# A change to a kernel

A Trainium2 kernel in Tile. Each change is traced through the code before it is run; then its result is given, and at the end why.

## The inputs

From the reference program:

~~~python
D_MODEL = 1024
BATCH = 1
SEQ = 256
DEPTH = 1
D_POOL = D_MODEL // 2
POOL_WINDOWS = (2, 4, 8, 16)
N_POOL_GROUPS = len(POOL_WINDOWS)
POOL_GROUP_DIM = D_POOL // N_POOL_GROUPS
V_HEAD_DIM = 64
N_HEADS = (D_MODEL // 2) // V_HEAD_DIM
D_ATTN = N_HEADS * V_HEAD_DIM
D_MIX = D_POOL + D_ATTN
QK_NOPE_DIM = 64
QK_ROPE_DIM = 32
QK_DIM = QK_NOPE_DIM + QK_ROPE_DIM
Q_LORA_RANK = D_MODEL // 4
KV_LORA_RANK = D_MODEL // 8
ROPE_THETA = 10000.0
Q_BLOCK = 128
D_IN_PROJ = D_POOL + Q_LORA_RANK + KV_LORA_RANK + QK_ROPE_DIM
N_EXPERTS = 32
TOP_K = 4
D_EXPERT = D_MODEL
SWIGLU_ALPHA = 1.702
SWIGLU_LIMIT = 7.0
MOE_BLOCK = 128
RMS_EPS = 1e-6
HEAD_DIM = 64
N_HEADS_2 = D_MODEL // HEAD_DIM
ML_HEADS = N_HEADS_2 // 4
FOX_HEADS = (N_HEADS_2 - ML_HEADS) // 2
MOBA_HEADS = N_HEADS_2 - ML_HEADS - FOX_HEADS
FOX_W = FOX_HEADS * HEAD_DIM
ML_W = ML_HEADS * HEAD_DIM
MOBA_W = MOBA_HEADS * HEAD_DIM
ML_CHUNK = 64
ML_CONV = 4
MOBA_BLOCK = 256
MOBA_TOPK = 3
ALIBI_MAX = 8.0
def setup_inputs(seed=0):
    out = dict(first_inputs(seed))
    for name, value in second_inputs(seed + 1).items():
        if name != "x":
            out[name + "_2"] = value
    return out
def setup_inputs(seed=0):
    import zlib
    import numpy as np
    out = dict(_drawn_inputs(seed))
    spreads = {}
    factors = {'b_gate_up': 8.0,
     'b_down': 8.0,
     'b_ada_2': 5.238,
     'norm1_g_2': 8.0,
     'norm2_g_2': 8.0,
     'fox_f_bias_2': 8.0,
     'fox_q_g_2': 8.0,
     'fox_k_g_2': 8.0,
     'ml_conv_b_2': 64.0,
     'ml_i_bias_2': 64.0,
     'ml_f_bias_2': 8.0,
     'ml_h_g_2': 53.041,
     'moba_q_g_2': 8.0,
     'moba_k_g_2': 8.0}
    for name, (base, spread) in spreads.items():
        noise = np.random.default_rng([zlib.crc32(name.encode()), seed]).standard_normal(out[name].shape)
        drawn = base * np.exp(spread * noise) if base else spread * noise
        out[name] = __import__('jax').numpy.asarray(drawn.astype(out[name].dtype))
    for name, factor in factors.items():
        out[name] = (out[name] * factor).astype(out[name].dtype)
    return out
~~~

## The kernel

This version passes the check below. Parts that the changes do not touch are left out, as marked.

~~~python
import math
from contextlib import contextmanager
import numpy as np
import concourse.bass as bass
import concourse.tile as tile
from concourse import mybir
from concourse._compat import with_exitstack
F32 = mybir.dt.float32
F32R = mybir.dt.float32r
BF = mybir.dt.bfloat16
I32 = mybir.dt.int32
U32 = mybir.dt.uint32
AF = mybir.ActivationFunctionType
OP = mybir.AluOpType
AX = mybir.AxisListType
PSUM = bass.MemoryType.PSUM
P = 128
T = 256
NT = 2
D = 1024
KD = 8
E = 32
CAP = 64
GRP = 4
OVF = 20
NH = 8
FOX, ML, MOBA = 6, 4, 6
FF = 2816
EPS = 1e-6
NEG = -1.0e30
MAGIC = 12582912.0
TWO_PI = 2.0 * math.pi
RING_W = 2048
KEPT = (0, 1, 2, 3, 4, 5, 8)
SPL = (6, 7, 12)
BIG = (10, 11)
YAT = 9
EXTRA = (14, 15, 16, 17, 18, 19)
VECS = (("g_attn_norm", 8), ("g_q_a", 2), ("g_kv_a", 1), ("g_out_pool", 4), ("g_out_attn", 4), ("g_ffn_norm", 8),
        ("norm1_g_2", 8), ("norm2_g_2", 8), ("ml_conv_w_2", 16), ("ml_conv_b_2", 4), ("c_2", 8), ("ml_h_g_2", 2),
        ("b_ada_2", 48), ("fox_q_g_2", 1), ("fox_k_g_2", 1), ("moba_q_g_2", 1), ("moba_k_g_2", 1),
        ("g_final", 8), ("pool_scale", 4), ("b_pool", 4))
ROWS = ("b_router", "fox_f_bias_2", "ml_i_bias_2", "ml_f_bias_2")
COLS = {}
NVEC = 0
for _n, _c in VECS:
    COLS[_n] = NVEC
    NVEC += _c
def pack(inputs):
    arrays = {k: np.ascontiguousarray(v) for k, v in inputs.items()}
    cols = []
    for name, n in VECS:
        v = arrays.pop(name).reshape(-1)
        if v.size == 64:
            v = np.concatenate([v, v])
        cols.append(v.reshape(n, P).T)
    rows = np.concatenate([arrays.pop(name).reshape(1, -1) for name in ROWS], axis=1)
    cols.append(np.repeat(rows, P, axis=0))
    cols.append(np.ascontiguousarray(arrays.pop("positions").reshape(NT, P).T).view(np.float32))
    arrays["vecs"] = np.ascontiguousarray(np.concatenate(cols, axis=1))
    arrays["w_router"] = np.ascontiguousarray(arrays["w_router"].reshape(KD, P, E).transpose(1, 0, 2))
    bias = arrays["b_gate_up"].reshape(E, 2, 2, 512).transpose(2, 0, 1, 3)
    arrays["bias"] = np.ascontiguousarray(np.repeat(bias[:, None], 2, axis=1).reshape(P, 2, 512))
    def block(name, k, nk, o, n):
        w = arrays[name]
        w = w.reshape(-1, P, w.shape[-1])
        return w[k:k + nk, :, o:o + n].transpose(1, 0, 2)
    moe = np.empty((E, 6, P, 2 * RING_W), np.float32)
    wg, wd = arrays["w_gate_up"].reshape(E, 4, 2, P, 2 * D), arrays["w_down"].reshape(E, 2, 4, P, D)
    moe[:, :4] = wg.transpose(0, 1, 3, 2, 4).reshape(E, 4, P, 4 * D)
    moe[:, 4:] = wd.transpose(0, 1, 3, 2, 4).reshape(E, 2, P, 4 * D)
    rest = [block(*src).reshape(-1) for _, src in specs() if len(src) == 5 and src[0] != "moe"]
    for name in {src[0] for _, src in specs() if len(src) == 5 and src[0] != "moe"} | {"w_gate_up", "w_down"}:
        arrays.pop(name, None)
    arrays["moe"] = moe
    arrays["rest"] = np.concatenate(rest)
    return arrays
def specs():
    out = []
    def add(key, *src):
        out.append((key, src))
    for k, n in W_R:
        add(("w_r", k), "w_in", k, n, 512, 416)
    for k in range(0, KD, 4):
        add(("w_u", k), "w_in", k, 4, 0, 512)
    add("w_q_b", "w_q_b", 0, 2, 0, 768)
    add("w_kv_b", "w_kv_b", 0, 1, 0, 1024)
    nada = [0]
    def ada(n):
        for i in range(nada[0], nada[0] + n):
            o, m, k, j = ADA[i]
            add(("ada", i), "w_ada_2", k, j, o, m)
        nada[0] += n
    for g in HEAD:
        if g == "pool":
            add("w_pool", "w_pool", 0, 4, 0, P)
        elif g == "ada":
            ada(1)
        elif g < 2:
            add(("w_op", g), "w_out", 0, 4, g * 512, 512)
        else:
            add(("w_out", g), "w_out", g, 2, 0, 1024)
    def dn(e):
        n = 2 if e == E - 1 else 4
        for k in range(0, KD, n):
            add(("dn", e, k), "moe", e, 4 + k // 4, k % 4, n)
    for e in range(E):
        for k in range(0, KD, 2):
            add(("gu", e, k), "moe", e, k // 2, 0, 2)
            if (e, k) == BD_AT:
                add(("bd",), "b_down")
        if e and e != OVF + 1:
            dn(e - 1)
        if e in (OVF, E - 1):
            dn(e)
    off = {"fq": (0, 384), "fk": (384, 384), "fv": (768, 390), "mqk": (1158, 512), "mv": (1670, 256),
           "mo": (1926, 264), "bq": (2190, 384), "bk": (2574, 384), "bv": (2958, 384)}
    for g in PROJ:
        if isinstance(g, int):
            ada(g)
            continue
        h = int(g[-1])
        add((g[:-1], h), "w_in_2", 4 * h, 4, *off[g[:-1]])
    for k in range(0, KD, 2):
        add(("wo2", k), "w_out_2", k, 2, 0, 1024)
    ada(4)
    for b in range(FF // 256):
        add(("fg", b), "w_gate_up_2", 0, KD, b * 256, 256)
        add(("fu", b), "w_gate_up_2", 0, KD, FF + b * 256, 256)
        add(("fd", b), "w_down_2", 2 * b, 2, 0, 1024)
    return out
RS = -1.0 / 8192
PROJ = ('fv0', 3, 'fv1', 'mo0', 1, 'mo1', 1, 'fq0', 1, 'fq1', 'fk0', 'fk1', 1, 'mqk0', 1, 2, 'mqk1', 'mv0', 1, 'mv1',
        'bq0', 1, 'bq1', 'bk0', 'bk1', 'bv0', 'bv1')
ADA = [(0, 2048, k, 1) for k in range(8)] + [(2048, 2048, k, 1) for k in range(8)] + [
    (4096, 1024, k, 2) for k in range(0, 8, 2)] + [(5120, 1024, k, 2) for k in range(0, 8, 2)]
HEAD = ('ada', 'ada', 'ada', 'pool', 'ada', 'ada', 'ada', 'ada', 'ada', 0, 1, 4, 6)
W_R = ((0, 2), (2, 2), (4, 4))
WARM = (14, 24)
BD_AT = (1, 6)
MODE = "ddddpppp" "pppppppp" "ddpp" "pppp"
GRPS = (0, 8, 16, 20, 24)
STEPS = (3, 2, 0, 0)
ASTEP = 2
QSTEP = (0, 1)
ADAT = (10, 11, 13, 15, 15, 15, 16, 17, 18, 20, 20, 20, 20)
F1 = 2
HT = 3
W1 = (2, 0, 1, 1, 1, 1, 0, 0, 0)
W2 = (1, 1, 1, 1, 1, 1, 2, 2, 1, 1, 2, 1)
W3 = (2, 1, 2, 0, 1, 2, 2, 1, 2)
LAST = ('gu', 31, 4)
SCAT_AT, TURN_AT = 1, 5
class Net:
    def __init__(self, ctx, tc, a, out):
        self.tc, self.nc, self.a, self.out = tc, tc.nc, a, out
        self.const = ctx.enter_context(tc.tile_pool(name="const", bufs=1))
        self.ringp = ctx.enter_context(tc.tile_pool(name="ring", bufs=1))
        self.uid = 0
        self.space = [None] * 7
        self.phase(F32, 0, 1, 2, 3, 4, 6)
        self.phase(F32R, 5)
        self.slots, self.held_by = sorted(KEPT + SPL + (YAT,)), {}
        self.kept = set(KEPT)
        self.turn = {"s": 0, "b": 0, "c": 0}
        self.ps = ctx.enter_context(tc.tile_pool(name="ps", bufs=4, space=PSUM))
        self.loads, self.tiles = [], {}
        self.issued = 0
    @contextmanager
    def ordered(self, *engines):
        bb = self.nc.cur_bb.bb
        n = len(bb.instructions)
        yield
        last = {}
        info = mybir.DependencyInfo(mybir.DependencyClass.NoSync, mybir.DependencyReason.DATA)
        for i in bb.instructions[n:]:
            if i.engine in engines:
                if i.engine in last:
                    self.tc.add_manual_dep(i, last[i.engine], info, reason="ordered")
                last[i.engine] = i.name
    def nm(self, s):
        self.uid += 1
        return f"{s}_{self.uid}"
    def tl(self, pool, shape, tag, bufs=1, dt=F32):
        return pool.tile(shape, dt, name=self.nm(tag), tag=tag, bufs=bufs)
    def acc(self):
        return self.ps.tile([P, 512], F32, name=self.nm("acc"), tag="acc", bufs=4)
    def tr(self):
        return self.ps.tile([P, 512], F32, name=self.nm("tr"), tag="tr", bufs=4)
    def plan(self, key, src, shape):
        self.loads.append((key, src, shape))
    def pick(self, n):
        free = [g for g in self.slots if self.issued < self.last or g in self.kept]
        if n == 1:
            return free[:1]
        for i, g in enumerate(free):
            if g ^ 1 in free[:i]:
                return [g & ~1, g | 1]
        return []
    def granule(self, g, n=1):
        return self.space[g // 2][:, g % 2 * RING_W:(g % 2 + n) * RING_W]
    def pump(self, upto=None):
        while self.issued < (upto or len(self.loads)):
            key, src, shape = self.loads[self.issued]
            n = 1
            for s in shape[1:]:
                n *= s
            got = self.pick(1 if n <= RING_W else 2)
            if not got:
                return
            for g in got:
                self.slots.remove(g)
            self.held_by[key] = got
            v = self.granule(got[0], len(got))[:shape[0], :n]
            if len(shape) == 3:
                v = v.rearrange("p (a b) -> p a b", a=shape[1])
            self.tc.keep_in_program_order(self.nc.sync.dma_start(v, src))
            self.tiles[key] = v
            self.issued += 1
    def phase(self, dt, *which):
        for i in which:
            self.space[i] = self.ringp.tile([P, RING_W * (1 if i == 6 else 2)], dt, name=self.nm("ring"), tag=f"ring{i}", bufs=1)
    def next_of(self, tag, dt=F32R):
        i = self.turn[tag]
        self.turn[tag] = i + 1
        if tag == "c":
            return self.ringp.tile([P, RING_W], dt, name=self.nm("cols"), tag=f"cols{i % 2}", bufs=1)
        return self.granule((SPL if tag == "s" else BIG)[i % (3 if tag == "s" else 2)])
    def big(self, shape, dt, tag="b"):
        n = 1
        for d in shape[1:]:
            n *= d
        t = self.next_of(tag, dt)[:shape[0], :n]
        return t.rearrange("p (a b) -> p a b", a=shape[1])
    def deepen(self, ep):
        self.phase(F32, 5)
        self.space += [ep.tile([P, 2 * RING_W], F32, name=f"extra{i}") for i in range(len(EXTRA) // 2)]
        self.slots += EXTRA + BIG
        self.pump()
    def chunk(self, key):
        return self.tiles[key]
    def release(self, key):
        self.slots += self.held_by.pop(key)
        self.pump()
    def table(self, i):
        nc = self.nc
        return nc.scalar.add_instruction(mybir.InstLoadActFuncSet(name=nc.get_next_instruction_name(),
                                                                  act_func_set_id=i, ins=[], outs=[]))
    def vcol(self, name, i=0, n=1):
        o = COLS[name] + i
        return self.vt[:, o:o + n]
    def mm(self, out, l, r, start, stop):
        self.nc.tensor.matmul(out, lhsT=l, rhs=r, start=start, stop=stop, skip_group_check=True)
    def mm3(self, out, l, r, start, stop):
        self.mm(out, l[0], r[0], start, False)
        self.mm(out, l[1], r[0], False, False)
        self.mm(out, l[0], r[1], False, stop)
    def pair(self, tag="s"):
        return self.next_of(tag)
# ... lines 260 to 273 left out
    def halves(self, w, t, pool=None):
        n = 1
        for d in w.shape[1:]:
            n *= d
        if pool is None:
            hi, lo = t[:, :n], t[:, RING_W // 2:RING_W // 2 + n]
        else:
            hi, lo = (self.tl(pool, [P, 1024], t, 3, F32R)[:, :n] for t in ("wh", "wl"))
        if len(w.shape) == 3:
            hi, lo = (t.rearrange("p (a b) -> p a b", a=w.shape[1]) for t in (hi, lo))
        return hi, lo
# ... lines 285 to 314 left out
    def meansq(self, dst, src, n, scratch):
        self.nc.scalar.activation(scratch, src, AF.Square, bias=0.0, scale=1.0 / math.sqrt(n), accum_out=dst)
    def warm(self, n):
        p = self.tr()
        for i in range(n):
            self.nc.tensor.transpose(p[:, :P], self.ident, self.ident)
    def rows_T(self, src, nk, k0, tt, hi, lo):
        nc = self.nc
        for g in range(0, nk, 4):
            p = self.tr()
            for j in range(4):
                nc.tensor.transpose(p[:, j * P:(j + 1) * P], src[:, (g + j) * P:(g + j + 1) * P], self.ident)
            t = p.rearrange("p (a b) -> p a b", a=4)
            dh, dl = (d[:, k0 + g:k0 + g + 4, tt * P:(tt + 1) * P] for d in (hi, lo))
            nc.scalar.copy(dh, t)
            nc.vector.tensor_tensor(dl, t, dh, op=OP.subtract)
    def plan_loads(self):
        a, at = self.a, 0
# ... lines 333 to 351 left out
    def constants(self):
        nc, a, c = self.nc, self.a, self.const
        self.eps = c.tile([P, 1], F32, name="eps")
        nc.vector.memset(self.eps, EPS)
        self.table(6)
        self.x = c.tile([P, NT, D], F32, name="x")
# ... lines 358 to 361 left out
        self.vt = c.tile([P, NVEC + 46 + NT], F32, name="vt")
# ... lines 363 to 365 left out
        self.ident = c.tile([P, P], F32, name="ident")
# ... lines 367 to 369 left out
    def constants2(self, hp):
        nc, a, c = self.nc, self.a, self.const
        self.dist = ji = c.tile([P, T], F32, name="ji")
# ... lines 373 to 375 left out
        self.tri = c.tile([P, P], F32, name="tri")
        nc.vector.tensor_scalar(self.tri, ji[:, :P], 0.0, None, op0=OP.is_ge)
        self.stri = c.tile([P, P], F32, name="stri")
        nc.vector.tensor_scalar(self.stri, ji[:, :P], 0.0, None, op0=OP.is_gt)
        self.ones = c.tile([P, P], F32, name="ones")
        nc.vector.memset(self.ones, 1.0)
        self.mask = c.tile([P, T], F32, name="mask")
# ... lines 383 to 385 left out
        self.iota_e = c.tile([P, E], F32, name="iota_e")
        nc.gpsimd.iota(self.iota_e, pattern=[[1, E]], base=0, channel_multiplier=0, allow_small_or_imprecise_dtypes=True)
        self.iota_c = c.tile([P, CAP], F32, name="iota_c")
# ... lines 389 to 391 left out
        self.bgu = c.tile([P, 2, 512], F32R, name="bgu")
        self.selb = c.tile([P, 2, E], F32, name="selb")
    def constants3(self):
        nc = self.nc
        nc.gpsimd.tensor_tensor(self.wrt, self.wrt, self.vcol("g_ffn_norm", 0, KD)[:, :, None].to_broadcast([P, KD, E]),
                                op=OP.mult)
        nc.gpsimd.memset(self.selb, 0.0)
        for q in range(4):
            r = slice(32 * q, 32 * q + 32)
            nc.gpsimd.tensor_copy(self.selb[r, q // 2, :], self.ident[r, r])
# ... lines 402 to 499 left out
    def head(self):
        nc, c = self.nc, self.const
        tl = self.tl
        with self.tc.tile_pool(name="hp", bufs=1, reuse_waits="tile") as hp:
# ... lines 504 to 508 left out
            ET = mybir.EngineType
# ... lines 510 to 524 left out
            H = lambda k, tt: (Hh[:, k, tt * P:(tt + 1) * P], Hl[:, k, tt * P:(tt + 1) * P])
# ... lines 526 to 605 left out
            def scores(h, p):
                self.mm(p[:, 0:P], qT[:, h, 0:P], kT[:, h, 0:P], True, True)
                self.mm(p[:, P:384], qT[:, h, P:T], kT[:, h, :], True, True)
            def finish(h, p, r):
                i = h // 2
                ya = tl(hp, [P, NT, P], "ya", 2)
                nc.vector.tensor_tensor(ya.rearrange("p t (h d) -> p t h d", h=2), p, r, op=OP.mult)
                late.append((i, ya))
            def flush():
                while late:
                    i, ya = late.pop()
                    q = self.tr()
                    for tt in range(NT):
                        nc.tensor.transpose(q[:, tt * P:(tt + 1) * P], ya[:, tt, :], self.ident)
                    nc.scalar.copy(Mh[:, 4 + i, :], q[:, :T])
                    nc.vector.tensor_tensor(Ml[:, 4 + i, :], q[:, :T], Mh[:, 4 + i, :], op=OP.subtract)
                    for tt in range(NT):
                        self.meansq(mq[:, tt, i:i + 1], ya[:, tt, :], 512, scr[:, tt * P:(tt + 1) * P])
            def wsplit(k, n):
                if k < 4:
                    return self.split(self.chunk(("w_op", n))[:, k:k + 2, :], hp, self.vcol("g_out_pool", k, 2))
                w = self.chunk(("w_out", k))[:, :, n * 512:(n + 1) * 512]
                return self.split(w, hp, self.vcol("g_out_attn", k - 4, 2))
            def wmm(p, w, k, tt, k0):
                for j in range(2):
                    l = (Mh[:, k + j, tt * P:(tt + 1) * P], Ml[:, k + j, tt * P:(tt + 1) * P])
                    self.mm3(p, l, (w[0][:, j], w[1][:, j]), k + j == k0, k + j == k0 + 3)
            def wadd(p, r, tt, n):
                d = self.x[:, tt, n * 512:(n + 1) * 512]
                nc.vector.scalar_tensor_tensor(d, p, r[:, tt:tt + 1], d, op0=OP.mult, op1=OP.add)
            def inv(ms, tag):
                r = self.rsqrt_act(hp, ms, tag, NT)
                nc.vector.tensor_scalar(r, r, -0.5, None, op0=OP.mult)
                return r
# ... lines 640 to 750 left out
    def ada_setup(self):
        nc, c = self.nc, self.const
        self.cs = c.tile([P, KD], F32, name="cs")
        v = self.vcol("c_2", 0, KD)
        nc.scalar.activation(self.cs, v, AF.Exp, bias=0.0, scale=-1.0)
        nc.vector.tensor_scalar(self.cs, self.cs, 1.0, None, op0=OP.add)
        nc.vector.reciprocal(self.cs, self.cs)
        nc.vector.tensor_tensor(self.cs, self.cs, v, op=OP.mult)
        self.mod = c.tile([P, 48], F32, name="mod")
        self.adan, self.aacc = 0, None
        self.mr = c.tile([P, 512], F32, name="mr")
# ... lines 762 to 801 left out
    def ada_to(self, n):
        self.ada_step(n - self.adan)
    def ada_finish(self, o, m):
        nc = self.nc
        n = m // 512
        p = self.tr()
        for i in range(4):
            nc.tensor.transpose(p[:, i * P:(i + 1) * P], self.mr[:, i * P:(i + 1) * P], self.ident)
        p = p.rearrange("p (i j x) -> p i j x", i=4, j=4)[:, :, :, 0]
        c = o // P
        d = self.mod[:, c:c + 4 * n].rearrange("p (j i) -> p i j", i=4)
        nc.vector.tensor_tensor(d, p[:, :, :n], self.vcol("b_ada_2", c, 4 * n).rearrange("p (j i) -> p i j", i=4), op=OP.add)
        if n < 4:
            nc.vector.tensor_tensor(d, p[:, :, n:], d, op=OP.add)
    def late_constants(self):
        nc, c = self.nc, self.const
        self.ada_finish(0, 2048)
        self.A1 = c.tile([P, KD], F32, name="A1")
        nc.vector.scalar_tensor_tensor(self.A1, self.mod[:, 8:16], 1.0, self.vcol("norm1_g_2", 0, KD), op0=OP.add,
                                       op1=OP.mult)
        self.qg = c.tile([P, 2], F32, name="qg")
        for i, n in enumerate(("fox", "moba")):
            nc.vector.scalar_tensor_tensor(self.qg[:, i:i + 1], self.vcol(n + "_q_g_2"), 0.125 * RS * RS,
                                           self.vcol(n + "_k_g_2"), op0=OP.mult, op1=OP.mult)
    def rowbc(self, dst, colsl, scale=1.0):
        nc = self.nc
        for n in range(2):
            p = self.tr()
            for j in range(4):
                k = n * 4 + j
                self.mm(p[:, j * P:(j + 1) * P], colsl[:, k:k + 1].to_broadcast([P, P]), self.ident, True, True)
            nc.scalar.activation(dst[:, n * 512:(n + 1) * 512], p, AF.Copy, scale=scale)
    def route_tiles(self, hp):
        tl = self.tl
        self.rt = [tl(self.const, [P, NT, n], t) for n, t in ((E, "lg"), (8, "v8"))]
        self.rt += [tl(hp, [P, NT, 8], "i8", 1, U32), tl(hp, [P, NT, 8], "if8")]
        self.hs = tl(hp, [P, NT, 2], "hs")
        self.hT = [tl(hp, [P, 4, T], "hT")]
        for t, n in (("msf", 1), ("raf", 1), ("rbf", 1), ("rao", NT), ("rbo", NT)):
            tl(hp, [P, n], t, 2)
    def route_setup(self, hp):
        c, tl = self.const, self.tl
        self.hh = self.big([P, NT, D], F32R, "c")
        self.hl = self.big([P, NT, D], F32R, "c")
        self.hT.append(tl(hp, [P, 1024], "wh", 3).rearrange("p (a b) -> p a b", a=4))
        self.lp = self.tr()
        self.G, self.rk, self.sel = (c.tile([P, NT, E], F32, name=n) for n in ("G", "rk", "sel"))
        self.rf = c.tile([P, NT], F32, name="rf")
# ... lines 850 to 863 left out
    def route_split(self, tt, n):
        nc = self.nc
        sl = slice(n * 512, (n + 1) * 512)
        x = self.x[:, tt, sl]
        hi = nc.scalar.copy(self.hh[:, tt, sl], x)
        lo = nc.vector.tensor_tensor(self.hl[:, tt, sl], x, self.hh[:, tt, sl], op=OP.subtract)
        if n:
            self.tc.keep_in_program_order(hi)
            self.tc.keep_in_program_order(lo)
# ... lines 873 to 902 left out
        nv = self.tl(mp, [P, NT], "nv")
        gs = self.tl(mp, [P, NT], "gs")
        keep = self.tc.keep_in_program_order
        keep(nc.vector.tensor_scalar(nv, v8[:, :, 0], -1.0, None, op0=OP.mult))
        for tt in range(NT):
            keep(nc.scalar.activation(ex[:, tt, :], lg[:, tt, :], AF.Exp, bias=nv[:, tt:tt + 1], scale=1.0))
        for tt in range(NT):
            keep(nc.vector.scalar_tensor_tensor(ex[:, tt, :], ex[:, tt, :], 1.0, sel[:, tt, :], op0=OP.mult, op1=OP.mult,
                                                accum_out=gs[:, tt:tt + 1]))
        nc.vector.reciprocal(gs, gs)
        for tt in range(NT):
            nc.vector.tensor_scalar(self.G[:, tt, :], ex[:, tt, :], gs[:, tt:tt + 1], None, op0=OP.mult)
    def counts(self, mp):
        nc = self.nc
        p = self.tr()
        for tt in range(NT):
            self.mm(p[:, 0:E], self.ones, self.sel[:, tt, :], tt == 0, tt == 1)
        cm = self.tl(mp, [P, 1], "cm")
        nc.vector.tensor_reduce(out=cm, in_=p[:, 0:E], axis=AX.X, op=OP.max)
        self.cmax = mp.tile([P, 1], I32, name="cmax")
        nc.vector.tensor_copy(self.cmax, cm)
        self.cnt = mp.tile([P, E], I32, name="cnt")
        nc.vector.tensor_copy(self.cnt, p[:, 0:E])
        self.Go = mp.tile([P, NT, E], F32, name="Go")
        nc.vector.scalar_tensor_tensor(self.Go, self.rk, float(CAP) + 0.5, self.G, op0=OP.is_gt, op1=OP.mult)
    def moe(self):
        nc, c, tl = self.nc, self.const, self.tl
        with self.tc.tile_pool(name="mp", bufs=1, reuse_waits="tile") as mp, \
                self.tc.tile_pool(name="ep", bufs=1, side="right", reuse_waits="tile") as ep:
            self.deepen(ep)
            xg, ST, pend = {}, {}, {}
            PM, PD = {}, {}
            acts, turned = {}, {}
            def select(g):
                e0 = g * GRP
                Pm = tl(mp, [P, NT, GRP, CAP], "Pm", 1, F32R)
                for tt in range(NT):
                    nc.vector.tensor_tensor(Pm[:, tt], self.rk[:, tt, e0:e0 + GRP][:, :, None].to_broadcast([P, GRP, CAP]),
                                            self.iota_c[:, None, :].to_broadcast([P, GRP, CAP]), op=OP.is_equal)
                PM[g] = Pm
                PD[g] = tl(mp, [P, NT, GRP, 2, CAP], "gF", 1)
                for tt in range(NT):
                    for s in range(2):
                        nc.gpsimd.tensor_copy(PD[g][:, tt, :, s], Pm[:, tt])
            def scale(g):
                rg = tl(mp, [P, 512], "rg")[:, :GRP * CAP]
                p = self.tr()
                for tt in range(NT):
                    self.mm(p[:, :256], self.rf[:, tt:tt + 1].to_broadcast([P, P]),
                            PM[g][:, tt].rearrange("p a b -> p (a b)").bitcast(F32), tt == 0, tt == 1)
                nc.scalar.copy(rg, p[:, :256])
                return rg
            def part(g, p, k, i):
                src = (self.hh, self.hl)[i]
                for j in range(2):
                    for tt in range(NT):
                        self.mm(p[:, j * 256:(j + 1) * 256], src[:, tt, (k + j) * P:(k + j + 1) * P],
                                PM[g][:, tt].rearrange("p a b -> p (a b)"), i + j + tt == 0, i == 1 and tt == 1)
            def evac(g, p, k, rg):
                x = tl(mp, [P, 2, GRP * CAP], "xg", 4)
                for j in range(2):
                    nc.vector.scalar_tensor_tensor(x[:, j, :], p[:, j * 256:(j + 1) * 256], self.vcol("g_ffn_norm", k + j), rg,
                                                   op0=OP.mult, op1=OP.mult)
                xg[g, k] = x
            def gather(g, rg, k):
                p = self.tr()
                part(g, p, k, 0)
                part(g, p, k, 1)
                evac(g, p, k, rg)
            def gather_first():
                select(0)
                self.route_split(1, 1)
                ps = [self.tr(), self.tr(), self.acc(), self.acc()]
                for k in range(0, KD, 2):
                    part(0, ps[k // 2], k, 0)
                rg = scale(0)
                for k in range(0, KD, 2):
                    part(0, ps[k // 2], k, 1)
                    evac(0, ps[k // 2], k, rg)
                self.gate_values(mp)
            def scat_T(g):
                s_ = tl(mp, [P, GRP, T], "ST", 1, F32R)
                Pd = PD.pop(g)
                for e in range(0, GRP, 2):
                    p = self.tr()
                    for j in range(2):
                        for tt in range(NT):
                            nc.tensor.transpose(p[:, j * T + tt * P:j * T + (tt + 1) * P],
                                                Pd[:, tt, e + j].rearrange("p a b -> p (a b)"), self.ident)
                    nc.vector.tensor_copy(s_[:, e:e + 2, :], p.rearrange("p (a b) -> p a b", a=2))
                ST[g] = s_
            def gate_up(e, rg, hooks):
                g, i = divmod(e, GRP)
                pg, pu = self.acc(), self.acc()
                sb = tl(mp, [P, 2, CAP], "sb", 2, F32R)
                nc.gpsimd.tensor_copy(sb, self.selb[:, :, e:e + 1].to_broadcast([P, 2, CAP]))
                for h, d in enumerate((pg, pu)):
                    self.mm(d, sb.rearrange("p a b -> p (a b)"), self.bgu[:, h, :], True, False)
                for k in range(KD):
                    w = self.chunk(("gu", e, k - k % 2))[:, k % 2]
                    for d, o in ((pg, 0), (pu, 1024)):
                        for s in range(2):
                            nc.tensor.matmul(d[64 * s:64 * s + 64, :], lhsT=xg[g, k - k % 2][:, k % 2, i * CAP:(i + 1) * CAP],
                                             rhs=w[:, o + s * 512:o + (s + 1) * 512], start=False, stop=k == KD - 1,
                                             skip_group_check=True)
                    if k % 2:
                        self.release(("gu", e, k - 1))
                    if rg is not None and k % 2:
                        gather(g + 1, rg, k - 1)
                    if k in hooks:
                        hooks[k]()
                acts[e] = self.swiglu(mp, pg, pu)
            def turn(e):
                act = acts.pop(e)
                p = self.tr()
                for j in range(4):
                    nc.tensor.transpose(p[:, j * P:(j + 1) * P], act[:, j * P:(j + 1) * P], self.ident)
                aT = turned[e] = tl(mp, [P, 4, P], "aT", 1)
                nc.scalar.activation(aT.rearrange("p a b -> p (a b)"), p, AF.Copy, scale=0.5)
                if e == E - 1:
                    self.tc.keep_in_program_order(self.table(6))
            def down(e):
                aT = turned.pop(e)
                pd = self.tr()
                n = 2 if e == E - 1 else 4
                for k in range(KD):
                    w = self.chunk(("dn", e, k - k % n))
                    for s in range(2):
                        nc.tensor.matmul(pd[64 * s:64 * s + 64, :], lhsT=aT[:, k % 4, (k // 4) * 64:(k // 4) * 64 + 64],
                                         rhs=w[:, k % n, s * 512:(s + 1) * 512], start=k == 0, stop=k == KD - 1,
                                         skip_group_check=True)
                    if k % n == n - 1:
                        self.release(("dn", e, k + 1 - n))
                yh, yl = tl(mp, [P, 512], "ys", 1, F32R), tl(mp, [P, 512], "yl", 1, F32R)
                i = nc.scalar.copy(yh, pd)
                j = nc.vector.tensor_tensor(yl, pd, yh, op=OP.subtract)
                if e == E - 1:
                    keep = self.tc.keep_in_program_order
                    keep(i)
                    keep(j)
                    self.phase(F32R, 3, 5, 6)
                    w = self.chunk(("fv", 0))
                    self.pre = [(w[:, 2 * q:2 * q + 2, :], *self.halves(w[:, 2 * q:2 * q + 2, :], self.pair("bs"[q])))
                                for q in range(2)]
                    for w, hi, lo in self.pre:
                        keep(nc.scalar.copy(hi, w))
                pend[e] = yh, yl
            def scatter(e):
                g, i = divmod(e, GRP)
                ys = pend.pop(e)
                for tt in range(NT):
                    for s in range(2):
                        p = self.tr()
                        for j in range(2):
                            ins = nc.tensor.matmul(p, lhsT=ST[g][64 * s:64 * s + 64, i, tt * P:(tt + 1) * P],
                                                   rhs=ys[j][64 * s:64 * s + 64, :], start=j == 0, stop=j == 1)
                            self.tc.keep_in_program_order(ins)
                        d = self.x[:, tt, s * 512:(s + 1) * 512]
                        ins = nc.vector.scalar_tensor_tensor(d, p, self.G[:, tt, e:e + 1], d, op0=OP.mult, op1=OP.add)
                        if e == E - 1:
                            self.tc.keep_in_program_order(ins)
            def b_down():
                GT = tl(mp, [E, T], "Pm")
                p = self.tr()
                for tt in range(NT):
                    nc.tensor.transpose(p[:E, tt * P:(tt + 1) * P], self.G[:, tt, :], self.ident)
                nc.vector.tensor_copy(GT, p[:E, :T])
                for tt in range(NT):
                    for n in range(2):
                        p = self.tr()
                        i = nc.tensor.matmul(p, lhsT=GT[:, tt * P:(tt + 1) * P], rhs=self.chunk(("bd",))[:, n * 512:(n + 1) * 512], start=True,
                                             stop=True)
                        self.tc.keep_in_program_order(i)
                        d = self.x[:, tt, n * 512:(n + 1) * 512]
                        nc.vector.tensor_tensor(d, p, d, op=OP.add)
                self.release(("bd",))
            gather_first()
            rg = None
            for e in range(E):
                hooks = {}
                if e - 2 in pend:
                    hooks[SCAT_AT] = lambda e=e: scatter(e - 2)
                if e - 1 in acts:
                    hooks[TURN_AT] = lambda e=e: turn(e - 1)
                gate_up(e, rg, hooks)
                rg = None
                if e - 1 in turned:
                    down(e - 1)
                if e == 0:
                    self.counts(mp)
                    self.late_constants()
                if e % GRP == 1 and e // GRP not in ST:
                    scat_T(e // GRP)
                if e == 1:
                    b_down()
                if e % GRP == GRP - 2 and e // GRP + 1 < E // GRP:
                    select(e // GRP + 1)
                    rg = scale(e // GRP + 1)
                if e in (OVF, E - 1):
                    turn(e)
                    scatter(e - 1)
                    if e // GRP not in ST:
                        scat_T(e // GRP)
                    down(e)
                if e == OVF:
                    scatter(e)
                    self.overflow(mp)
                if e == E - 3:
                    self.gF = tl(mp, [P, D], "gF")
                    self.rowbc(self.gF, self.vcol("g_final", 0, KD))
            self.y = self.granule(YAT).rearrange("p (a b) -> p a b", a=NT)
            self.s = self.const.tile([P, NT, 4], F32, name="sz")
            scr = tl(mp, [P, D], "gc", 1, BF)
            def sums(tt, h):
                x, y, s = self.x, self.y, self.s[:, tt]
                sl = slice(h * 512, (h + 1) * 512)
                (nc.vector if tt else nc.gpsimd).tensor_tensor(y[:, tt, sl], x[:, tt, sl], self.gF[:, sl], op=OP.mult)
                if tt and h:
                    nc.vector.tensor_tensor_reduce(out=scr[:, sl], in0=x[:, tt, sl], in1=x[:, tt, sl], scale=1.0 / D,
                                                   scalar=0.0, op0=OP.mult, op1=OP.add, accum_out=s[:, h:h + 1])
                else:
                    self.meansq(s[:, h:h + 1], x[:, tt, sl], D, scr[:, sl])
                self.meansq(s[:, 2 + h:3 + h], y[:, tt, sl], D, scr[:, sl])
            scatter(E - 1)
            for tt in range(NT):
                for h in range(2):
                    sums(tt, h)
    def swiglu(self, mp, pg, pu):
        nc = self.nc
        gc = mp.tile([P, 512], F32, name=self.nm("gc"), tag="gc", bufs=1)
        sg = mp.tile([P, 512], F32, name=self.nm("sg"), tag="sg", bufs=1)
        uc = mp.tile([P, 512], F32, name=self.nm("uc"), tag="uc", bufs=1)
        nc.vector.tensor_scalar(gc, pg, 7.0, None, op0=OP.min)
        nc.scalar.activation(sg, gc, AF.Tanh, scale=0.851)
        nc.vector.tensor_scalar(uc, pu, 7.0, -7.0, op0=OP.min, op1=OP.max)
        nc.vector.scalar_tensor_tensor(uc, uc, 1.0, gc, op0=OP.add, op1=OP.mult)
        nc.vector.scalar_tensor_tensor(sg, sg, 1.0, uc, op0=OP.add, op1=OP.mult)
        return sg
    def overflow(self, mp):
        nc, tc, a = self.nc, self.tc, self.a
        wm = a["moe"]
        bg = a["b_gate_up"].rearrange("l e n -> (l e) n")
        def piece(src):
            w = mp.tile([P, 512], F32, name=self.nm("ow"), tag="Pm", bufs=1)
            nc.sync.dma_start(w, src)
            return w
        def expert(e, tt, hT):
            pd = [self.acc(), self.acc()]
            for n in range(2):
                ps = [self.acc(), self.acc()]
                for k in range(KD):
                    for i in range(2):
                        c = i * 1024 + n * 512
                        o = k % 2 * 2048 + c
                        w = piece(wm[bass.ds(e, 1), k // 2, :, o:o + 512].rearrange("o p n -> p (o n)"))
                        self.mm(ps[i], hT[:, k, :], w, k == 0, k == KD - 1)
                gu = []
                for i in range(2):
                    c = i * 1024 + n * 512
                    b = mp.tile([P, 512], F32, name=self.nm("ob"), tag=("rg", "ys")[i], bufs=1)
                    nc.sync.dma_start(b, bg[bass.ds(e, 1), c:c + 512].to_broadcast([P, 512]))
                    nc.vector.tensor_tensor(b, ps[i], b, op=OP.add)
                    gu.append(b)
                act = self.swiglu(mp, gu[0], gu[1])
                p = self.tr()
                for j in range(4):
                    nc.tensor.transpose(p[:, j * P:(j + 1) * P], act[:, j * P:(j + 1) * P], self.ident)
                aT = mp.tile([P, 4, P], F32, name=self.nm("oT"), tag="aT", bufs=1)
                nc.scalar.activation(aT.rearrange("p a b -> p (a b)"), p, AF.Copy, scale=0.5)
                for k in range(4):
                    for i in range(2):
                        c = k * 1024 + i * 512
                        w = piece(wm[bass.ds(e, 1), 4 + n, :, c:c + 512].rearrange("o p n -> p (o n)"))
                        self.mm(pd[i], aT[:, k, :], w, n + k == 0, n == 1 and k == 3)
            for i in range(2):
                d = self.x[:, tt, i * 512:(i + 1) * 512]
                nc.vector.scalar_tensor_tensor(d, pd[i], self.Go[:, tt, bass.ds(e, 1)], d, op0=OP.mult, op1=OP.add)
        m = nc.values_load(self.cmax[0:1, 0:1], min_val=0, max_val=T)
        with tc.If(m > CAP):
            for tt in range(NT):
                hT = self.tl(mp, [P, KD, P], "gF", 1)
                for g in range(0, KD, 4):
                    h = self.tl(mp, [P, 512], "ys", 1)
                    sl = slice(g * P, g * P + 512)
                    nc.vector.tensor_tensor(h, self.hh[:, tt, sl], self.hl[:, tt, sl], op=OP.add)
                    nc.vector.tensor_scalar(h, h, self.rf[:, tt:tt + 1], None, op0=OP.mult)
                    p = self.tr()
                    for j in range(4):
                        nc.tensor.transpose(p[:, j * P:(j + 1) * P], h[:, j * P:(j + 1) * P], self.ident)
                    nc.vector.tensor_tensor(hT[:, g:g + 4, :], p.rearrange("p (a b) -> p a b", a=4),
                                            self.vcol("g_ffn_norm", g, 4)[:, :, None].to_broadcast([P, 4, P]), op=OP.mult)
                with tc.For_i(0, E, 1) as e:
                    n = nc.values_load(self.cnt[0:1, bass.ds(e, 1)], min_val=0, max_val=T)
                    with tc.If(n > CAP):
                        expert(e, tt, hT)
    def rsqrt_neg2(self, pool, v, n, tag):
        nc = self.nc
        r = self.tl(pool, [P, n], "ra" + tag)
        t = self.tl(pool, [P, n], "rb" + tag)
        nc.scalar.activation(r, v, AF.Ln, bias=0.0, scale=1.0)
        nc.scalar.activation(r, r, AF.Exp, bias=0.0, scale=-0.5)
        nc.vector.tensor_tensor(t, r, r, op=OP.mult)
        nc.vector.tensor_tensor(t, t, v, op=OP.mult)
        nc.vector.scalar_tensor_tensor(t, t, 3.0, r, op0=OP.subtract, op1=OP.mult)
        return t
    def row_scale(self, bp, r):
        nc = self.nc
        p = self.tr()
        for tt in range(NT):
            i = nc.tensor.matmul(p[:, tt * P:(tt + 1) * P], lhsT=r[:, tt:tt + 1].to_broadcast([P, P]), rhs=self.ident,
                                 start=True, stop=True)
            self.tc.keep_in_program_order(i)
        t = self.tl(bp, [P, T], "rw")
        nc.scalar.activation(t, p[:, :T], AF.Copy, scale=-0.5)
        return t
    def columns(self, x):
        ps = []
        for k in range(0, KD, 2):
            p = self.acc().rearrange("p (a b) -> p a b", a=2)
            for j in range(2):
                for tt in range(NT):
                    self.nc.tensor.transpose(p[:, j, tt * P:(tt + 1) * P], x[:, tt, (k + j) * P:(k + j + 1) * P], self.ident)
            ps.append(p)
        return ps
    def modulate(self, bp, ps, Xh, Xl, A, sh, r, then=None):
        nc = self.nc
        for k in range(0, KD, 2):
            t = self.tl(bp, [P, 2, T], "ht", 2)
            for j in range(2):
                c = k + j
                nc.vector.scalar_tensor_tensor(t[:, j], ps[k // 2][:, j], A[:, c:c + 1], r, op0=OP.mult, op1=OP.mult)
                nc.scalar.activation(Xh[:, c, :], t[:, j], AF.Identity, bias=sh[:, c:c + 1], scale=1.0)
                nc.vector.scalar_tensor_tensor(Xl[:, c, :], t[:, j], sh[:, c:c + 1], Xh[:, c, :], op0=OP.add, op1=OP.subtract)
            if then and k == 0:
                then()
    def block2(self):
        nc, x, tl = self.nc, self.x, self.tl
        with self.tc.tile_pool(name="bp", bufs=1, reuse_waits="tile") as bp:
            s, y = self.s, self.y
            v = tl(bp, [P, NT, 2], "vz")
            self.adat = iter(ADAT + (20,) * 20)
            self.g1 = []
            ps = self.columns(y)
            self.ada_to(next(self.adat))
            nc.vector.tensor_tensor(v, s[:, :, 0:4:2], s[:, :, 1:4:2], op=OP.add)
            nc.vector.tensor_scalar(v[:, :, 0], v[:, :, 0], EPS, None, op0=OP.add)
            nc.vector.scalar_tensor_tensor(v[:, :, 1], v[:, :, 0], EPS, v[:, :, 1], op0=OP.mult, op1=OP.add)
            r = self.rsqrt_neg2(bp, v.rearrange("p a b -> p (a b)"), 2 * NT, "z").rearrange("p (a b) -> p a b", a=NT)
            low = lambda w, hi, lo: self.tc.keep_in_program_order(nc.vector.tensor_tensor(lo, w, hi, op=OP.subtract))
            low(*self.pre[0])
            rw = self.row_scale(bp, r[:, :, 1])
            self.ada_to(next(self.adat))
            r1 = tl(bp, [P, NT], "r1")
            nc.vector.tensor_scalar(r1, r[:, :, 0], -0.5, None, op0=OP.mult)
            Xh = self.big([P, KD, T], F32R, "c")
            Xl = self.big([P, KD, T], F32R, "c")
            self.modulate(bp, ps, Xh, Xl, self.A1, self.mod[:, 0:8], rw, lambda: low(*self.pre[1]))
            self.pre = [t[1:] for t in self.pre]
            def rescale():
                for tt in range(NT):
                    i = nc.scalar.activation(x[:, tt, :], y[:, tt, :], AF.Copy, scale=r1[:, tt:tt + 1])
                    self.tc.keep_in_program_order(i)
            g2 = self.tl(bp, [P, D], "g2")
            self.mixer(bp, Xh, Xl, g2, rescale)
            Xh = self.big([P, KD, T], F32R, "c")
            Xl = self.big([P, KD, T], F32R, "c")
            A2 = self.tl(bp, [P, KD], "A2")
            nc.vector.scalar_tensor_tensor(A2, self.mod[:, 32:40], 1.0, self.vcol("norm2_g_2", 0, KD), op0=OP.add,
                                           op1=OP.mult)
            scr = tl(bp, [P, D], "scr", 1, BF)
            s = tl(bp, [P, NT, 2], "vy")
            v = tl(bp, [P, NT], "vx")
            for tt in range(NT):
                for h in range(2):
                    self.meansq(s[:, tt, h:h + 1], x[:, tt, h * 512:(h + 1) * 512], D, scr[:, :512])
            ps = self.columns(x)
            self.ada_to(22)
            nc.vector.scalar_tensor_tensor(v, s[:, :, 0], EPS, s[:, :, 1], op0=OP.add, op1=OP.add)
            rw = self.row_scale(bp, self.rsqrt_neg2(bp, v, NT, "y"))
            self.ada_to(24)
            self.modulate(bp, ps, Xh, Xl, A2, self.mod[:, 24:32], rw)
            self.ffn(bp, Xh, Xl, g2)
    def mixer(self, bp, Xh, Xl, g2, rescale):
        nc, x = self.nc, self.x
        def tl(shape, tag, bufs=1, dt=F32):
            return self.tl(bp, shape, tag, bufs, dt)
        def proj(name, n, p):
            for h in range(2):
                w = self.chunk((name, h))
                for q in range(2):
                    s = self.pre.pop(0) if self.pre else self.split(w[:, 2 * q:2 * q + 2, :])
                    for kk in range(2):
                        k = 4 * h + 2 * q + kk
                        for tt in range(NT):
                            l = (Xh[:, k, tt * P:(tt + 1) * P], Xl[:, k, tt * P:(tt + 1) * P])
                            self.mm3(p[tt][:, :n], l, (s[0][:, kk, :], s[1][:, kk, :]), k == 0, k == KD - 1)
                    if q:
                        self.release((name, h))
                    yield
        def xs(name, n):
            p = [self.acc(), self.acc()]
            for _ in proj(name, n, p):
                pass
            return p
        def take(gen, n):
            for _ in range(n):
                next(gen, None)
        def heads(p, out, gain):
# ... lines 1311 to 1320 left out
            def transposed():
                for tt in range(NT):
                    q = self.tr()
                    for j in range(3):
                        nc.tensor.transpose(q[:, j * P:(j + 1) * P], sq[:, tt, j * P:(j + 1) * P], self.ident)
                    qv = q[:, :384].rearrange("p (a b) -> p a b", a=3)
                    if gain is None:
                        nc.scalar.copy(out[:, :, tt * P:(tt + 1) * P], qv)
                    else:
                        nc.scalar.activation(out[:, :, tt * P:(tt + 1) * P], qv, AF.Copy, scale=gain)
# ... lines 1331 to 1333 left out
        def to_Y(k, y, gain=None):
            p = self.tr()
            for tt in range(NT):
                nc.tensor.transpose(p[:, tt * P:(tt + 1) * P], y[:, tt, :], self.ident)
            if gain is not None:
                t = tl([P, T], "yt", 2)
                nc.vector.tensor_scalar(t, p[:, :T], gain, None, op0=OP.mult)
            else:
                t = p[:, :T]
            nc.scalar.copy(Yh[:, k, :], t)
            nc.vector.tensor_tensor(Yl[:, k, :], t, Yh[:, k, :], op=OP.subtract)
# ... lines 1345 to 1352 left out
        def p_fv():
            p = xs("fv", 390)
            for tt in range(NT):
                nc.scalar.copy(fv[:, tt, :], p[tt][:, :384])
                nc.vector.tensor_tensor(z[:, tt, 0:6], p[tt][:, 384:390], self.rv[:, 32:38], op=OP.add)
        def p_mo():
            p = xs("mo", 264)
            for tt in range(NT):
                nc.scalar.activation(mo[:, tt, :], p[tt][:, 8:264], AF.Tanh, scale=0.5)
                nc.vector.tensor_tensor(it[:, tt, :], p[tt][:, 0:4], self.rv[:, 38:42], op=OP.add)
                nc.vector.tensor_tensor(z[:, tt, 6:10], p[tt][:, 4:8], self.rv[:, 42:46], op=OP.add)
# ... lines 1364 to 1399 left out
        def qkmm(p, qT, kT, pr, b, last):
            q, k = qT[b:b + 64, pr], kT[b:b + 64, pr]
            self.mm(p[:, 0:P], q[:, 0:P], k[:, 0:P], True, last)
            self.mm(p[:, P:384], q[:, P:T], k, False, last)
        def add_row(p, i, start):
            self.mm(p[:, 0:384], sel[:, i:i + 1].to_broadcast([20, P]), rT, start, True)
        def fin(k0):
            def f(h, p):
                k = k0 + h // 2
                nc.scalar.copy(Yh[:, k, :], p)
                nc.vector.tensor_tensor(Yl[:, k, :], p, Yh[:, k, :], op=OP.subtract)
            return f
# ... lines 1412 to 1415 left out
        def fox(point):
            def scores(h, p):
                qkmm(p, qT0, kT0, h // 2, (h % 2) * 64, False)
                add_row(p, h, False)
            self.attention(bp, FOX, scores, lambda h: self.mask, lambda h, kt: fv[:, kt, h * 64:(h + 1) * 64], 1.0, fin(0),
                           self.tr, point, True)
# ... lines 1422 to 1512 left out
        def moba(point):
            self.attention(bp, MOBA, lambda h, p: qkmm(p, qT1, kT1, h // 2, (h % 2) * 64, True), lambda h: al[0][:, h, :],
                           lambda h, kt: bv[:, kt, h * 64:(h + 1) * 64], 1.0, fin(5), self.tr, point, True)
        def fill1():
            yield from conv()
            p = [self.acc(), self.acc()]
            yield from proj("mv", 256, p)
            for tt in range(NT):
                nc.scalar.copy(mv[:, tt, :], p[tt][:, :256])
        def fill2():
            t = None
            for name, dst, gain in (("bq", qT1, self.qg[:, 1:2]), ("bk", kT1, None), ("bv", None, None)):
                p = [self.acc(), self.acc()]
                for i, _ in enumerate(proj(name, 384, p)):
                    if i == HT and t:
                        t()
                    yield
                if dst is not None:
                    t = heads(p, dst, gain)
            for tt in range(NT):
                nc.scalar.copy(bv[:, tt, :], p[tt][:, :384])
        al = []
        def slopes(n):
            if not al:
                al.append(tl([P, MOBA, T], "al"))
            for h in range(n, n + 2):
                i = nc.vector.scalar_tensor_tensor(al[0][:, h, :], self.dist, 2.0 ** (-8.0 * (h + 1) / MOBA), self.mask,
                                                   op0=OP.mult, op1=OP.add)
                self.tc.keep_in_program_order(i)
# ... lines 1542 to 1544 left out
            def prepare(k):
                ws[k] = self.split(self.chunk(("wo2", k - k % 2))[:, k % 2, :])
            def early(q):
                w = self.chunk(("fg", 0))
                self.pre.append(self.split(w[:, 4 * q:4 * q + 4, :], pin=True))
            def part(k, tt, n, last):
                l = (Yh[:, k, tt * P:(tt + 1) * P], Yl[:, k, tt * P:(tt + 1) * P])
                self.mm3(po[tt][n], l, [t[:, n * 512:(n + 1) * 512] for t in ws[k]], k == 0, last)
            def add(tt, n):
                d = self.x[:, tt, n * 512:(n + 1) * 512]
                t = tl([P, 512], "sq", 2)
                keep = self.tc.keep_in_program_order
                keep(nc.vector.tensor_tensor(t, po[tt][n], self.g1[0][:, n * 512:(n + 1) * 512], op=OP.mult))
                keep(nc.vector.tensor_tensor(d, t, d, op=OP.add))
# ... lines 1559 to 1583 left out
        def ada():
            self.ada_to(next(self.adat))
            if self.adan >= 16 and not self.g1:
                self.g1.append(tl([P, D], "q4", 3))
                self.ada_finish(2048, 2048)
                self.rowbc(self.g1[0], self.mod[:, 16:24])
        def flush():
            for f in late:
                f()
            late.clear()
# ... lines 1594 to 1608 left out
        def b1(h, c):
            if c == 0:
                flush()
            take(f1, W1[h // 2 * 3 + c])
            if c == 2:
                ada()
        def b2(h, c):
            if c == 0:
                flush()
                if h < 3:
                    slopes(2 * h)
            take(f2, W2[h * 3 + c])
            if c == 2:
                ada()
        def b3(h, c):
            if h and c == 0:
                flush()
            take(f3, W3[h // 2 * 3 + c])
            if h == 0 and c == 2:
                flush()
# ... lines 1629 to 1670 left out
        def down(b):
            w = self.chunk(("fd", b))
            ah, al = act.pop(b)
            ws = []
            for j in range(2):
                ws.append(self.split(w[:, j, :]))
            for tt in range(NT):
                for n in range(2):
                    for j in range(2):
                        self.mm3(po[tt][n], (ah[:, j, tt * P:(tt + 1) * P], al[:, j, tt * P:(tt + 1) * P]),
                                 [t[:, n * 512:(n + 1) * 512] for t in ws[j]], b == 0 and j == 0, b == nb - 1 and j == 1)
            self.release(("fd", b))
# ... lines 1683 to 1699 left out
def build(ctx, tc, a, out):
    n = Net(ctx, tc, a, out)
    n.plan_loads()
    n.last = [l[0] for l in n.loads].index(LAST)
    n.constants()
    n.pump()
    n.ada_setup()
    n.head()
    n.moe()
    n.block2()
_OUTS = [((1, 256, 1024), "float32")]
def kernel(**inputs):
# ... lines 1712 to 1718 left out
    for name, a in pack(inputs).items():
        arrays[f"in_{name}_dram"] = a
        args[name] = nc.dram_tensor(f"in_{name}_dram", a.shape, _mybir.dt.from_np(a.dtype), kind="ExternalInput").ap()
    shape, dtype = _OUTS[0]
    out = nc.dram_tensor("out_0_dram", shape, _mybir.dt.from_np(_np.dtype(dtype)), kind="ExternalOutput").ap()
# ... lines 1724 to 1728 left out
~~~

## The check

Each version is built for the chip and then run in the instruction-level simulator with its race detector on. The run must end, and the outputs must be finite and agree with the reference within bounds. A version can fail by a data race, a semaphore race, a deadlock, NaN or inf, wrong values, a read of memory that it has not written, or a refusal by the build. The simulator fills memory that was never written with NaN and refuses most reads of bytes that still belong to an earlier tile. Tile gives a tile its slot at its first write; tiles of one tag take their slots in the order in which the code first writes them, while other ready work may be reordered; a deadlock over slots is found when the kernel is built.

## Change 1, to the kernel above

~~~diff
--- before.py
+++ after.py
@@ -22,7 +22,7 @@
 E = 32
 CAP = 64
 GRP = 4
-OVF = 20
+OVF = 30
 NH = 8
 FOX, ML, MOBA = 6, 4, 6
 FF = 2816
@@ -1100,7 +1100,8 @@
                     rg = scale(e // GRP + 1)
                 if e in (OVF, E - 1):
                     turn(e)
-                    scatter(e - 1)
+                    if e - 1 in pend:
+                        scatter(e - 1)
                     if e // GRP not in ST:
                         scat_T(e // GRP)
                     down(e)
~~~

### Trace

1. Hunk by hunk.
   - Hunk 1: `OVF = 20` becomes 30. It moves the `dn` entries in `specs`, the special iteration in `moe`, and the `overflow` call. Tags reached by `overflow` are "gF", "ys", "rg", "Pm", "aT", "gc", "sg", "uc", plus PSUM "acc" and "tr".
   - Hunk 2: `scatter(e - 1)` becomes guarded by `if e - 1 in pend`. It touches `pend` and, through `scatter`, `self.x`.

2. Load order with 30.
   - For e=1, `if e and e != OVF + 1: dn(e - 1)` adds dn0, and a middle trip e=20 adds gu20, dn19 only.
   - At e=30 the list gets gu30, dn29, dn30. At e=31 the test `e != 31` fails, so dn30 is not repeated, and `e in (OVF, E - 1)` adds dn31.
   - Consumption: `down(29)`, `down(30)` after gate_up(30), then gate_up(31), `down(31)`. The orders agree. `LAST = ('gu', 31, 4)` still exists. After it only kept granules are picked: 0/1, 2/3, 4/5 are pairs for the 4096-word gu loads, and dn31 with n=2 fits one granule. This closes.

3. Does any dictionary access fail?
   - Trip e=20 is now ordinary: `scatter(18)` and `turn(19)` are hooks, then `down(19)`.
   - Trip e=21 finds 19 in `pend` and 20 in `acts`, so the pipeline is unbroken. `scat_T(5)` runs at e=21 by `e % GRP == 1`, before `scatter(20)` at e=22.
   - Trip e=30: hooks `scatter(28)` and `turn(29)`; `down(29)` sets pend[29]. Then `turn(30)`, `scatter(29)`, `down(30)`, `scatter(30)`, `overflow(mp)`. `ST[7]` exists from e=29.
   - Trip e=31: pend is empty and acts has no 30. After `turn(31)`, the new guard finds 30 absent and skips; unguarded, `pend.pop(30)` would have raised an error. `down(31)` sets pend[31], and the final `scatter(E - 1)` takes it. The guard is right.

4. Do tiles live across the new place of `overflow` share its tags?
   - "Pm": PM[7] was last read by gathers during e=27, since `rg = scale(7)` is made at e=26. It is free.
   - "ys": pend[30] was scattered before the call, so its reads precede.
   - "rg": rg for group 7 ended with its evacuations. "aT": `turned.pop(30)` in `down(30)` was its last use. "sg": acts[30] was transposed in `turn(30)`.
   - These close.

5. What about "gF"? Three kinds of tile use it with one slot: `PD[g] = tl(mp, [P, NT, GRP, 2, CAP], "gF", 1)`, `hT = self.tl(mp, [P, KD, P], "gF", 1)`, and `self.gF = tl(mp, [P, D], "gF")`. Each is 1024 words, 4 KiB per partition, so size is no issue.
   - PD[7] is written at e=26 and last read by `scat_T(7)` at e=29.
   - `if e == E - 3:` holds at e=29, where `self.rowbc(self.gF, ...)` writes self.gF. That takes the single slot.
   - At e=30 `overflow` writes `hT[:, g:g + 4, :]`, the next first write of the tag.
   - self.gF is read only by `sums`: `tensor_tensor(y[:, tt, sl], x[:, tt, sl], self.gF[:, sl], op=OP.mult)`, after `scatter(E - 1)`.

6. Could the `sums` reads run ahead and free the slot? They read `x`, and `overflow` updates the same `self.x` through `d` in `expert`; `scatter(31)` updates it later still. So `sums` depends on the overflow block, which needs `hT`, which needs the release of self.gF, which waits for `sums`. That is a cycle.
   - Does the runtime condition `m > CAP` avoid it? No: the `If` body is scheduled as a unit and its tiles need slots whether or not it is taken.
   - In the version with 20, `hT` came at e=20, after `scat_T(5)` emptied PD[5], and self.gF came nine trips later. The order of the two is now reversed.

7. Remaining places. `cnt`, `Go` and `cmax` are written at e=0 by `counts`, and `hh`, `hl`, `rf` have no printed overwrite before block2, so the inputs of `overflow` are still there. `gate_values` and `plan_loads` are partly left out, and the cycle does not rest on them.

8. Weighing: the load order and the guard hold. The "gF" slot cycle is certain on every schedule, because a true dependency through `self.x` keeps `sums` behind `overflow`. The forecast is a deadlock over the single "gF" slot, found when the kernel is built.

Verdict before the run: it deadlocks (chance of passing: 3 in 100).

### Result

The version deadlocked.

~~~text
DeadlockException: Deadlock detected!
Tile gF_813_4888 (needed by I-4887, BassTileConditionalBlock from kernel.py::1182) is waiting for a slot of tag 'gF' of pool 'mp' (bufs=1); all of that tag's slots are held by gF_782_4704.
If the tiles on a line above must be live at the same time, raise bufs= for their tag or give some of them another tag.
  line 1725, in kernel: with _tile.TileContext(nc) as tc:
~~~

## Trying a fix

Steps 5 and 6 found it: `gF_782_4704` is `self.gF`, written in trip 29, and `gF_813_4888` is the `hT` of the overflow block. With `OVF = 30` the trip for `self.gF` must not precede `overflow`; sharing the slot then works again without a second buffer.

~~~diff
--- before.py
+++ after.py
@@ -1109,5 +1109,5 @@
                     scatter(e)
                     self.overflow(mp)
-                if e == E - 3:
+                if e == max(OVF, E - 3):
                     self.gF = tl(mp, [P, D], "gF")
                     self.rowbc(self.gF, self.vcol("g_final", 0, KD))
~~~

The test now holds in trip 30, below the `overflow` call, so the slot passes from PD[7] to the two `hT` tiles and then to `self.gF`, whose readers come later. The order is acyclic and no space is added. `rowbc` needs two "tr" tiles, which rotate freely. The remaining risk is a fault hidden by the deadlock, such as the late conditional block meeting the kept loads or the table load in trip 31; both follow it in program order. Chance of passing: 88 in 100.

The patched version passed the check.

The pass bears out that first writing `self.gF` after the overflow block removes the cycle, and the check found no further fault; the patched version was not run on a chip. The patch cures the fault, keeps `OVF = 30` and moves the write of `self.gF` from trip 29 to trip 30. The forecast says that the kept loads follow the block in program order; `n.pump()` already issues loads before `n.moe()`, and the releases up to trip 30 issue more, so only those issued from trip 31 on follow it.

## Why change 1 failed

The rule is Tile's: tiles of one tag are first written in code order, and with `bufs=1` each waits until the tile before it has had its last use. A holder whose last read depends on the waiting tile can therefore never give up the slot. Before the change, `OVF = 20` protected these lines by putting `overflow` nine trips ahead of the `self.gF` write.

The trace in hindsight. The forecast was right. Step 6 decided it: `sums` reads `self.x`, which the overflow block updates, so the slot cannot be freed first. Step 5, which gives the order of the first writes, holds as well. The result settles step 6's claim that the block needs its slots at build time, since the message names a BassTileConditionalBlock as the one waiting. Step 7 rested partly on left-out lines, as it said. The failing run says nothing of the values, since the build stopped; the patched version, also with `OVF = 30`, passed.

To carry over. When a change moves a call past the first write of another tile, list the tiles of each tag that the call writes, and check that the slots of that tag are not all held by earlier tiles whose last uses must follow the call. With one slot, a single such tile is enough for a deadlock.
